# A change to a kernel

A Trainium2 kernel in Tile. Each change is traced through the code before it is run; then its result is given, and at the end why.

## The inputs

From the reference program:

~~~python
D_MODEL = 1024
BATCH = 1
SEQ = 512
DEPTH = 1
MIX_WIDTH = D_MODEL
NSA_WIDTH = MIX_WIDTH // 2
NSA_HEAD_DIM = 64
NSA_HEADS = NSA_WIDTH // NSA_HEAD_DIM
NSA_KV_HEADS = 2
NSA_GROUP = NSA_HEADS // NSA_KV_HEADS
NSA_KV_WIDTH = NSA_KV_HEADS * NSA_HEAD_DIM
CMP_STRIDE = 16
CMP_BLOCK = 2 * CMP_STRIDE
CMP_HIDDEN = 4 * NSA_HEAD_DIM
SEL_BLOCK = 64
N_SELECT = 16
WINDOW = 512
Q_BLOCK = 128
FORCED_SCORE = 1.0e4
MLSTM_WIDTH = MIX_WIDTH - NSA_WIDTH
MLSTM_HEADS = 4
MLSTM_V_DIM = MLSTM_WIDTH // MLSTM_HEADS
MLSTM_QK_DIM = MLSTM_V_DIM // 2
MLSTM_QK_WIDTH = MLSTM_HEADS * MLSTM_QK_DIM
MLSTM_CHUNK = 64
CONV_WIDTH = 4
REL_BUCKETS = 32
REL_MAX_DISTANCE = 128
MEM_TOKENS = 256
XATTN_HEADS = 4
XATTN_HEAD_DIM = D_MODEL // XATTN_HEADS
D_FF = -(-8 * D_MODEL // (3 * 256)) * 256
NORM_EPS = 1e-6
NEG_INF = -1.0e30
IN_WIDTH = sum(IN_SIZES)
IN_OFFSETS = tuple(int(o) for o in np.cumsum(IN_SIZES)[:-1])
kernel_name = 'hymba_nsa_mlstm_hybrid_layer'
~~~

The reference program's inputs, by name, type and shape:

~~~text
x: float32 [1, 512, 1024]
mem: float32 [1, 256, 1024]
rel_bias: float32 [8, 32]
mix_norm_pre: float32 [1, 1024]
w_in: float32 [1, 1024, 2848]
cmp_pos_k: float32 [1, 32, 64]
cmp_pos_v: float32 [1, 32, 64]
cmp_w1_k: float32 [1, 2048, 256]
cmp_w2_k: float32 [1, 256, 64]
cmp_w1_v: float32 [1, 2048, 256]
cmp_w2_v: float32 [1, 256, 64]
conv_w: float32 [1, 4, 512]
conv_b: float32 [1, 512]
mlstm_gate_bias: float32 [1, 2, 4]
mlstm_norm: float32 [1, 512]
w_out: float32 [1, 1024, 1024]
mix_norm_post: float32 [1, 1024]
xattn_norm_pre: float32 [1, 1024]
mem_norm: float32 [1, 1024]
w_xq: float32 [1, 1024, 1024]
w_xkv: float32 [1, 1024, 2048]
w_xo: float32 [1, 1024, 1024]
xattn_norm_post: float32 [1, 1024]
ffn_norm_pre: float32 [1, 1024]
w_gate_up: float32 [1, 1024, 5632]
w_down: float32 [1, 2816, 1024]
ffn_norm_post: float32 [1, 1024]
~~~

## The kernel

This version passes the check below. Parts that the changes do not touch are left out, as marked.

~~~python
import math
from contextlib import ExitStack
import concourse.bass as bass
import concourse.tile as tile
from concourse import mybir
from concourse._compat import with_exitstack
F32 = mybir.dt.float32
F32R = mybir.dt.float32r
AF = mybir.ActivationFunctionType
OP = mybir.AluOpType
AX = mybir.AxisListType
P = 128
S = 512
D = 1024
NT = S // P
KT = D // P
HD = 64
NH = 8
M = 256
FF = 2816
EPS = 1e-6
BIG = 1.0e30
DBG = None
# ... lines 24 to 40 left out
def hybrid_layer(ctx, tc, a, out):
    nc = tc.nc
    ENT = ctx.enter_context
    cst = ENT(tc.tile_pool(name="cst", bufs=1))
    rp = ENT(tc.tile_pool(name="rp", bufs=2))
    wp = ENT(tc.tile_pool(name="wp", bufs=4))
    tp = ENT(tc.tile_pool(name="tp", bufs=6))
    sl = ENT(tc.tile_pool(name="sl", bufs=6))
    gp = ENT(tc.tile_pool(name="gp", bufs=42))
    sm = ENT(tc.tile_pool(name="sm", bufs=1))
    dr = ENT(tc.tile_pool(name="dr", bufs=1, space=bass.MemoryType.DRAM))
    psum = tc.tile_pool(name="psA", bufs=1, space=bass.MemoryType.PSUM, reuse_waits="tile")
    ps = psum.__enter__()
    late = [False]
    BUFS = {"sc": 3, "tr": 2, "pv": 1, "d": 2}
    x, mem = a["x"][0], a["mem"][0]
    def dbg(name, ap):
        if DBG is not None:
            DBG(nc, name, ap)
    def bank(tag, name=None):
        if late[0]:
            return ps.tile([P, 512], F32, tag="b", name=name or "bk_" + tag, bufs=8)
        return ps.tile([P, 512], F32, tag=tag, name=name or "bk_" + tag, bufs=BUFS[tag])
    def slot(shape, dt=F32, name="slot"):
        return sl.tile(shape, dt, tag="S", name=name)
    def gran(shape=(P, 512), dt=F32, name="gran"):
        return gp.tile(list(shape), dt, tag="G", name=name)
    def w4(shape, dt=F32, name="w4"):
        return wp.tile(shape, dt, tag="W", name=name)
    def x4(shape, dt=F32, name="x4"):
        return tp.tile(shape, dt, tag="T", name=name)
    def rawt(shape, name="raw"):
        return rp.tile(shape, F32, tag="raw", name=name)
    def small(shape, name, bufs=2):
        return sm.tile(shape, F32, tag=name, name=name, bufs=bufs)
    def split(hi, lo, src, eng=None, scale=None):
        if scale is None:
            nc.scalar.activation(hi, src, AF.Copy)
            (eng or nc.vector).tensor_tensor(lo, src, hi.bitcast(F32), op=OP.subtract)
        else:
            nc.scalar.activation(hi, src, AF.Copy, scale=scale)
            nc.vector.scalar_tensor_tensor(lo, src, scale, hi.bitcast(F32), op0=OP.mult, op1=OP.subtract)
    def kview(w):
        return w.rearrange("(k p) c -> p k c", p=P)
    w_in = a["w_in"][0]
    wv = kview(w_in)
    cc = cst.tile([P, 257], F32, name="cc")
    nc.scalar.dma_start(cc[:, 0:128], a["consts"][:, 0:128])
    ident, cmask, rowmask = cc[:, 0:128], cc[:, 128:256], cc[:, 256:257]
    mhalf = cst.tile([P, 8], F32, name="mhalf")
    nc.vector.memset(mhalf, -0.5)
    def gain_bc(ap):
        g = [gran(name="gain") for _ in range(2)]
        for n in range(2):
            nc.scalar.dma_start(g[n], ap[:, 512 * n:512 * n + 512].to_broadcast([P, 512]))
        return g
    class Big:
        def __init__(self, name="hT"):
            self.h = [slot([P, 4, 512], F32R, name=name + "h") for _ in range(2)]
            self.l = [slot([P, 4, 512], F32R, name=name + "l") for _ in range(2)]
        def hi(self, k, c0=0, c1=512):
            return self.h[k // 4][:, k % 4, c0:c1]
        def lo(self, k, c0=0, c1=512):
            return self.l[k // 4][:, k % 4, c0:c1]
        def store(self, g, c0, c1, src):
            split(self.h[g][:, :, c0:c1], self.l[g][:, :, c0:c1], src)
    class Fine:
        def __init__(self, name, n=512):
            self.name, self.n, self.t = name, n, {}
        def get(self, k):
            if k not in self.t:
                if self.n == 512:
                    self.t[k] = tuple(gran((P, 512), F32R, name=self.name + q) for q in "hl")
                else:
                    g = gran((P, 2, self.n), F32R, name=self.name)
                    self.t[k] = (g[:, 0, :], g[:, 1, :])
            return self.t[k]
        def hi(self, k, c0=0, c1=None):
            return self.get(k)[0][:, c0:c1 or self.n]
        def lo(self, k, c0=0, c1=None):
            return self.get(k)[1][:, c0:c1 or self.n]
    def rstd_of(ss, n, scale=None):
        e = small([P, n], "rs_e", 4)
        if scale is None:
            nc.vector.tensor_scalar(e, ss, EPS, None, op0=OP.add)
        else:
            nc.vector.tensor_scalar(e, ss, scale, EPS, op0=OP.mult, op1=OP.add)
        r = small([P, n], "rs_r", 4)
        nc.gpsimd.tensor_tensor(r, e, mhalf[:, 0:n], op=OP.pow)
        return r
    def prenorm(xi, i, gain, H, tag="tr"):
        ss = small([P, 1], "ss", 4)
        xn = x4([P, D], name="xn")
        nc.scalar.activation(xn, xi, AF.Square, scale=1.0 / 32.0, accum_out=ss)
        r = rstd_of(ss, 1)
        for g in range(2):
            c = slice(512 * g, 512 * g + 512)
            nc.vector.scalar_tensor_tensor(xn[:, c], xi[:, c], r, gain[g], op0=OP.mult, op1=OP.mult)
            b = bank(tag, "bk_pn")
            for k in range(4):
                kk = 4 * g + k
                nc.tensor.transpose(b[:, 128 * k:128 * k + 128], xn[:, 128 * kk:128 * kk + 128], ident)
            b3 = b.rearrange("p (k t) -> p k t", k=4)
            H.store(g, 128 * i, 128 * i + 128, b3)
    def postnorm(srcs, gain, xi, xo, ss2=None):
        t = x4([P, D], name="pn")
        if ss2 is None:
            ss2 = small([P, 2], "ss2", 4)
            todo = (0, 1)
        else:
            todo = (1,)
        for n in todo:
            nc.scalar.activation(t[:, 512 * n:512 * n + 512], srcs[n], AF.Square, scale=1.0 / 32.0,
                                 accum_out=ss2[:, n:n + 1])
        ss = small([P, 1], "ss", 4)
        nc.vector.tensor_tensor(ss, ss2[:, 0:1], ss2[:, 1:2], op=OP.add)
        r = rstd_of(ss, 1)
        for n in range(2):
            c = slice(512 * n, 512 * n + 512)
            nc.vector.scalar_tensor_tensor(t[:, c], srcs[n], r, gain[n], op0=OP.mult, op1=OP.mult)
            nc.gpsimd.tensor_tensor(xo[:, c], t[:, c], xi[:, c], op=OP.add)
    def mm3(o, wh, wl, xh, xl, start, stop):
        nc.tensor.matmul(o, lhsT=wl, rhs=xh, start=start, stop=False)
        nc.tensor.matmul(o, lhsT=wh, rhs=xl, start=False, stop=False)
        nc.tensor.matmul(o, lhsT=wh, rhs=xh, start=False, stop=stop)
    def dense_T(*args, **kw):
        for _ in dense_tiles(*args, **kw):
            pass
    def dense_tiles(w, c0, nt, X, evac, n=512, tag="d", eng=None):
        raw = rawt([P, KT, 128 * nt])
        nc.sync.dma_start(raw, kview(w)[:, :, c0:c0 + 128 * nt])
        for j in range(nt):
            hi, lo = w4([P, KT, P], F32R, name="whi"), w4([P, KT, P], F32R, name="wlo")
            split(hi, lo, raw[:, :, 128 * j:128 * j + 128], eng)
            b = bank(tag, "bk_dT")
            for k in range(KT):
                mm3(b[:, 0:n], hi[:, k], lo[:, k], X.hi(k), X.lo(k), k == 0, k == KT - 1)
            evac(j, b)
            yield
    def dense_N(w, c0, X, nt, evac, tag="d"):
        banks = [bank(tag, "bk_dN") for _ in range(nt)]
        for g in range(2):
            raw = rawt([P, 4, 512])
            nc.sync.dma_start(raw, kview(w)[:, 4 * g:4 * g + 4, c0:c0 + 512])
            for q in range(2):
                hi, lo = w4([P, 2, 512], F32R, name="whi"), w4([P, 2, 512], F32R, name="wlo")
                split(hi, lo, raw[:, 2 * q:2 * q + 2, :])
                for i in range(nt):
                    for k in range(2):
                        kk = 4 * g + 2 * q + k
                        t = (128 * i, 128 * i + 128)
                        mm3(banks[i], X.hi(kk, *t), X.lo(kk, *t), hi[:, k], lo[:, k], kk == 0, kk == KT - 1)
        for i in range(nt):
            evac(i, banks[i])
    H = Big()
    g_row = gran((1, 2, 256), name="g_row")
    g_row2 = gran((1, 2, 256), name="g_row")
    ones = cst.tile([1, P], F32, name="ones")
    nc.vector.memset(ones, 1.0)
    g_in = []
    for n, g in enumerate((g_row, g_row2)):
        nc.scalar.dma_start(g.rearrange("o a b -> o (a b)"), a["mix_norm_pre"][:, 512 * n:512 * n + 512])
        b = bank("tr", "bk_g")
        nc.tensor.matmul(b, lhsT=ones, rhs=g.rearrange("o a b -> o (a b)"), start=True, stop=True)
        t = gran(name="gain")
        nc.vector.tensor_copy(t, b)
        g_in.append(t)
    gb = cst.tile([P, 8], F32, name="gb")
    nc.scalar.dma_start(gb, a["mlstm_gate_bias"][0].rearrange("(o i) h -> o (i h)", o=1).to_broadcast([P, 8]))
    gt_all = cst.tile([P, NT, 24], F32, name="gt_all")
    gl = cst.tile([P, NT, 8], F32, name="gl")
    vst = [gran((P, 4, P), F32R, name="vst") for _ in range(NT)]
    mvx = []
    wa, wm = [], []
    xin = [None] * NT
    def load_x(i):
        if i % 2 == 0:
            xin[i] = slot([P, 2, D], name="xin")
            xin[i + 1] = xin[i][:, 1, :]
            xin[i] = xin[i][:, 0, :]
        nc.sync.dma_start(xin[i], x[128 * i:128 * i + 128, :])
    def load_a(g):
        raw = rawt([P, 4, 288])
        k = slice(4 * g, 4 * g + 4)
        nc.sync.dma_start(raw[:, :, 0:128], wv[:, k, 896:1024])
        nc.sync.dma_start(raw[:, :, 128:280], wv[:, k, 1152:1304])
        nc.sync.dma_start(raw[:, :, 280:288], wv[:, k, 2328:2336])
        for k in range(4):
            hi, lo = gran((P, 288), F32R, name="wah"), gran((P, 288), F32R, name="wal")
            split(hi, lo, raw[:, k, :])
            wa.append((hi, lo))
    def load_m(g):
        raw = rawt([P, 4, 512])
        nc.sync.dma_start(raw, wv[:, 4 * g:4 * g + 4, 1816:2328])
        for k in range(4):
            hi, lo = gran((P, 512), F32R, name="wmh"), gran((P, 512), F32R, name="wml")
            split(hi, lo, raw[:, k, :])
            wm.append((hi, lo))
    load_x(0)
# ... lines 240 to 270 left out
    rbT = cst.tile([33, NH], F32, name="rbT")
# ... lines 272 to 275 left out
    for c0, c1 in ((0, 512), (512, 640)):
        b = bank("tr", "bk_rb")
        nc.tensor.matmul(b[0:8, 0:c1 - c0], lhsT=rbT, rhs=oh[:, c0:c1], start=True, stop=True)
        nc.scalar.activation(fb[:, c0:c1], b[0:8, 0:c1 - c0], AF.Copy)
    fd = dr.tile([P, NH, 640], F32, name="fd")
    nc.scalar.dma_start(fd.rearrange("p h y -> h p y"), fb.rearrange("h (o y) -> h o y", o=1).to_broadcast([NH, P, 640]))
    nB = {}
    def load_bias(h):
        nB[h] = gran(name="nB")
        nc.sync.dma_start(nB[h], bass.AP(tensor=fd.tensor, offset=fd.offset + 127 + 640 * h,
                                           ap=[[NH * 640 - 1, P], [1, 512]]))
    for h in range(4):
        load_bias(h)
    posT = {}
    for n in ("k", "v"):
        pt = small([16, P], "pt", 1)
        nc.scalar.dma_start(pt, a["cmp_pos_" + n][0].rearrange("(j r) d -> j (r d)", r=2))
        b = bank("tr", "bk_pos")
        nc.tensor.transpose(b[:, 0:16], pt, ident[0:16, 0:16])
        posT[n] = cst.tile([P, 16], F32, name="posT" + n)
        nc.vector.tensor_copy(posT[n], b[:, 0:16])
    Xb = {}
    def ev_kcvc(j, b):
        n = "kv"[j]
        Xb[n] = [gran((P, 8, 64), name="Xb") for _ in range(2)]
        for X in Xb[n]:
            nc.gpsimd.memset(X, 0.0)
        for kv in range(2):
            for r in range(2):
                full = b[64 * kv:64 * kv + 64, :].rearrange("p (b j r) -> p r j b", r=2, j=8)
                pt = posT[n][64 * r:64 * r + 64, :]
                for q in range(2):
                    nc.vector.tensor_tensor(Xb[n][q][64 * r:64 * r + 64, :, 32 * kv:32 * kv + 31],
                                            full[:, r, :, q:q + 31],
                                            pt[:, 8 * q:8 * q + 8].rearrange("p (j o) -> p j o", o=1).to_broadcast([64, 8, 31]),
                                            op=OP.add)
    def stack_k(src, A, B, s):
        nc.scalar.activation(A[0:64], src, AF.Copy, scale=s)
        nc.scalar.activation(A[64:128], src, AF.Copy, scale=s)
        for q in range(2):
            nc.vector.scalar_tensor_tensor(B[64 * q:64 * q + 64], src, s, A[64 * q:64 * q + 64].bitcast(F32),
                                           op0=OP.mult, op1=OP.subtract)
    def stack_q(b, dst, odd, scale):
        r0, r1 = (64, 0) if odd else (0, 64)
        src = b[r0:r0 + 64, :]
        nc.scalar.activation(dst[r0:r0 + 64], src, AF.Copy, scale=scale)
        nc.vector.scalar_tensor_tensor(dst[r1:r1 + 64], src, scale, dst[r0:r0 + 64].bitcast(F32),
                                       op0=OP.mult, op1=OP.subtract)
    kst = {}
    def ev_k(br):
        def f(j, b):
            for kv in range(2):
                A, B = gran((P, 512), F32R, name="kA"), gran((P, 512), F32R, name="kB")
                stack_k(b[64 * kv:64 * kv + 64, :], A, B, 1.0)
                kst[br, kv] = (A, B)
        return f
    qst = {}
    def ev_q(base):
        def f(j, b):
            for o in range(2):
                t = gran((P, 512), F32R, name="qst")
                stack_q(b, t, o, -0.125)
                qst[base + 2 * j + o] = t
        return f
    kcmp = cst.tile([P, 64], F32, name="kcmp")
    vz = cst.tile([P, 2, 4, 64], F32, name="vz")
    nc.gpsimd.memset(vz, 0.0)
    def compress(n):
        w1 = kview(a["cmp_w1_" + n][0])
        hb = [bank("d", "bk_hb") for _ in range(2)]
        for g in range(2):
            raw = rawt([P, 8, 256])
            nc.sync.dma_start(raw, w1[:, 8 * g:8 * g + 8, :])
            for k in range(8):
                kk = 8 * g + k
                for c in range(2):
                    nc.tensor.matmul(hb[c][:, 0:64], lhsT=raw[:, k, 128 * c:128 * c + 128], rhs=Xb[n][g][:, k, :],
                                     start=kk == 0, stop=kk == 15)
        hid = small([P, 2, 64], "hid", 1)
        th = small([P, 2, 64], "th", 1)
        for c in range(2):
            nc.scalar.activation(th[:, c, :], hb[c][:, 0:64], AF.Tanh, scale=0.5)
            nc.vector.scalar_tensor_tensor(hid[:, c, :], th[:, c, :], 1.0, hb[c][:, 0:64], op0=OP.add, op1=OP.mult)
        w2 = small([P, 2, 2, 64], "w2")
        for q in range(2 if n == "k" else 1):
            nc.scalar.dma_start(w2[:, :, q, :], a["cmp_w2_" + n][0].rearrange("(c p) d -> p c d", p=P))
        b = bank("d", "bk_cmp")
        if n == "k":
            for c in range(2):
                nc.tensor.matmul(b[:, 0:64], lhsT=w2[:, c].rearrange("p q d -> p (q d)"), rhs=hid[:, c, :],
                                 start=c == 0, stop=c == 1)
            nc.scalar.activation(kcmp, b[:, 0:64], AF.Copy, scale=0.5)
        else:
            hid4 = gran((P, 4, P), name="hid4")
            nc.vector.tensor_copy(hid4.rearrange("p v (g b) -> p v g b", g=4),
                                  hid.rearrange("p c (v o b) -> p (c v) o b", v=2, o=1).to_broadcast([P, 4, 4, 32]))
            for kv in range(2):
                for c in range(2):
                    nc.tensor.matmul(b[:, 64 * kv:64 * kv + 64], lhsT=hid4[:, 2 * c + kv, :],
                                     rhs=w2[:, c, 0, :], start=c == 0, stop=c == 1)
                for g in range(4):
                    nc.scalar.activation(vz[32 * g:32 * g + 32, kv, g, :], b[32 * g:32 * g + 32, 64 * kv:64 * kv + 64],
                                         AF.Copy, scale=0.5)
    dense_T(w_in, 512, 2, H, ev_kcvc)
# ... lines 380 to 390 left out
    nc.scalar.activation(e_, e_, AF.Exp, scale=-1.0)
# ... lines 392 to 402 left out
    for c, dst in ((0, ir), (4, lr)):
# ... lines 404 to 417 left out
    rd = dr.tile([4, 512], F32, name="rd")
    nc.scalar.dma_start(rd, rr)
    nc.vector.tensor_tensor(ir, ir, br_, op=OP.subtract)
    nc.scalar.activation(mr, mr, AF.Exp, scale=-1.0)
    idx = {}
    ub = cst.tile([P, 14, 4], F32, name="ub")
# ... lines 424 to 442 left out
    pcT = cst.tile([P, NT, P], F32, name="pcT")
    def compressed(kv, i):
        nv = 7 + 8 * i
        n = 4
        h0 = 4 * kv
        b = bank("sc", "bk_pc")
        b3 = b[:, 0:128].rearrange("p (h c) -> p h c", c=32)
        for h in range(n):
            nc.tensor.matmul(b3[:, h, :], lhsT=qst[h0 + h][:, 128 * i:128 * i + 128].bitcast(F32),
                             rhs=kcmp[:, 32 * kv:32 * kv + 32], start=True, stop=True)
        pc = small([P, n, 32], "pc")
        nc.gpsimd.memset(pc, 0.0)
        x0 = 384 - 128 * i + 31
        for h in range(n):
            nc.vector.tensor_tensor(pc[:, h, 0:nv], b3[:, h, 0:nv], nB[h0 + h][:, x0:x0 + 16 * (nv - 1) + 1:16], op=OP.add)
        mn = small([P, n, 1], "mn")
        v = pc[:, :, 0:nv]
        nc.vector.tensor_reduce(mn, v, axis=AX.X, op=OP.min)
        nc.vector.tensor_tensor(v, v, mn.to_broadcast([P, n, nv]), op=OP.subtract)
        nc.scalar.activation(v, v, AF.Exp, scale=-1.0)
        sc = small([P, n, 1], "sc")
        nc.vector.tensor_reduce(sc, v, axis=AX.X, op=OP.add)
        cf = small([P, n, 1], "cf")
        nc.vector.reciprocal(cf, sc)
        nc.vector.tensor_tensor(cf, cf, gates[:, i, h0:h0 + n, 0:1], op=OP.mult)
        if i == 0:
            nc.vector.tensor_scalar(cf, cf, rowmask, None, op0=OP.mult)
        nc.vector.tensor_tensor(v, v, cf.to_broadcast([P, n, nv]), op=OP.mult)
        b = bank("tr", "bk_pcT")
        nc.tensor.transpose(b[:, 0:128], pc.rearrange("p h c -> p (h c)"), ident)
        nc.scalar.activation(pcT[:, i], b[:, 0:128], AF.Copy)
    Y = Fine("yT")
    yr = {}
    def scores(kv, i, pr):
        n = 128 * (i + 1)
        nn = max(n, 256)
        sums = small([P, 2, 2], "sums", 3)
        pt = {}
        for br in range(2):
            for hh in range(2):
                h = 4 * kv + 2 * pr + hh
                b = bank("sc")
                for q in range(2):
                    nc.tensor.matmul(b[:, 0:nn], lhsT=qst[h][:, 128 * i:128 * i + 128], rhs=kst[br, kv][q][:, 0:nn],
                                     start=q == 0, stop=q == 1)
                s = gran(name="s")
                mx = small([P, 1], "mx", 6)
                nc.vector.tensor_tensor_reduce(out=s[:, 0:n], in0=b[:, 0:n], in1=nB[h][:, 384 - 128 * i:384 - 128 * i + n],
                                               scale=1.0, scalar=3.0e38, op0=OP.add, op1=OP.min, accum_out=mx)
                nc.scalar.activation(s[:, 0:n], s[:, 0:n], AF.Exp, bias=mx, scale=-1.0, accum_out=sums[:, br, hh:hh + 1])
                pt[br, hh] = s
        cf = small([P, 2, 2], "acf", 3)
        nc.vector.reciprocal(cf, sums)
        h0 = 4 * kv + 2 * pr
        nc.vector.tensor_tensor(cf, cf, gates[:, i, h0:h0 + 2, 1:3].rearrange("p h r -> p r h"), op=OP.mult)
        for br in range(2):
            for hh in range(2):
                s = pt[br, hh]
                c = cf[:, br, hh:hh + 1]
                if (br, hh) == (1, 0):
                    nc.scalar.activation(s[:, 0:n], s[:, 0:n], AF.Copy, scale=c)
                else:
                    eng = nc.gpsimd if (br, hh) == (1, 1) else nc.vector
                    eng.tensor_scalar(s[:, 0:n], s[:, 0:n], c, None, op0=OP.mult)
        return pt
    def values(kv, i, pr, pt):
        m = i + 1
        pTs = []
        rows = [(br, hh) for br in range(2) for hh in range(2)]
        per = {1: 2, 2: 2}.get(m, 1)
        for r0 in range(0, 4, per):
            br, hh = rows[r0]
            if hh == 0:
                pTs.append([x4([P, m, 2, P], F32R, name="pT" + q) for q in "hl"])
            b = bank("tr")
            for z in range(per):
                for j in range(m):
                    nc.tensor.transpose(b[:, 128 * (m * z + j):128 * (m * z + j) + 128],
                                        pt[br, hh + z][:, 128 * j:128 * j + 128], ident)
            b3 = b[:, 0:128 * m * per].rearrange("p (h j t) -> p j h t", h=per, j=m)
            split(*(t[:, :, hh:hh + per, :] for t in pTs[br]), b3)
        b = bank("pv")
        o = b[:, 0:256].rearrange("p (h t) -> p h t", h=2)
        mms = [(br, j, q) for br in range(2) for j in range(m) for q in range(2)]
        for br, j, q in mms:
            nc.tensor.matmul(o, lhsT=vst[j][:, 2 * br + kv, :], rhs=pTs[br][q][:, j],
                             start=(br, j, q) == mms[0], stop=(br, j, q) == mms[-1])
            if (br, j, q) == mms[0]:
                for hh in range(2):
                    nc.tensor.matmul(o[0:64, hh, :], lhsT=vz[:, kv, 2 * pr + hh, :], rhs=pcT[:, i, :],
                                     start=False, stop=False)
        t1 = small([64, 256], "t1")
        nc.scalar.activation(t1, b[64:128, 0:256], AF.Copy)
        kt = 2 * kv + pr
        if i == 0:
            yr[kt] = gran(name="yr")
        for hh in range(2):
            nc.vector.tensor_tensor(yr[kt][64 * hh:64 * hh + 64, 128 * i:128 * i + 128],
                                    b[0:64, 128 * hh:128 * hh + 128], t1[:, 128 * hh:128 * hh + 128], op=OP.add)
        if i == NT - 1:
            split(Y.hi(kt), Y.lo(kt), yr[kt], nc.gpsimd)
    cw = cst.tile([P, 4, 4], F32, name="cw")
    cb = cst.tile([P, 4], F32, name="cb")
    hn = cst.tile([P, 4], F32, name="hn")
# ... lines 547 to 552 left out
    zc, sg = {}, {}
    def ev_conv(base):
        def f(j, b):
            c = base + j
            u = gran(name="u")
            y = zc[c] = gran(name="zc")
            nc.scalar.activation(u, b, AF.Copy)
            nc.vector.tensor_scalar(y, u, cw[:, c, 3:4], cb[:, c:c + 1], op0=OP.mult, op1=OP.add)
            for w in range(3):
                d = 3 - w
                nc.vector.scalar_tensor_tensor(y[:, d:512], u[:, 0:512 - d], cw[:, c, w:w + 1], y[:, d:512],
                                               op0=OP.mult, op1=OP.add)
            nc.scalar.activation(u, y, AF.Tanh, scale=0.5)
            nc.vector.scalar_tensor_tensor(y, u, 1.0, y, op0=OP.add, op1=OP.mult)
        return f
    def ev_mo(base):
        def f(j, b):
            c = base + j
            sg[c] = gran(name="sg")
            nc.scalar.activation(sg[c], b, AF.Tanh, scale=0.5)
            nc.vector.tensor_scalar(sg[c], sg[c], 1.0, hn[:, c:c + 1], op0=OP.add, op1=OP.mult)
        return f
    class Mem:
        def __init__(self):
            self.t = [[gran((P, 2, M), F32R, name="mem" + q) for q in "hl"] for _ in range(4)]
        def hi(self, k, c0=0, c1=M):
            return self.t[k // 2][0][:, k % 2, c0:c1]
        def lo(self, k, c0=0, c1=M):
            return self.t[k // 2][1][:, k % 2, c0:c1]
        def store(self, g, c0, c1, src):
            for q in range(2):
                split(*(t[:, :, c0:c1] for t in self.t[2 * g + q]), src[:, 2 * q:2 * q + 2, :])
    w_xkv = a["w_xkv"][0]
    Kx = Fine("Kx", M)
    Vx = {}
    def ev_kx(base):
        def f(j, b):
            split(Kx.hi(base + j), Kx.lo(base + j), b[:, 0:M])
        return f
    def ev_vx(c):
        def f(i, b):
            Vx[i, c] = (gran((P, 512), F32R, name="Vh"), gran((P, 512), F32R, name="Vl"))
            split(*Vx[i, c], b)
        return f
    def mem_norm():
        g_mem = gain_bc(a["mem_norm"])
        G = Mem()
        mi = rawt([P, 2, D])
        nc.sync.dma_start(mi, mem.rearrange("(i p) c -> p i c", p=P))
        for i in range(2):
            prenorm(mi[:, i, :], i, g_mem, G)
        return G
    t0s, wid, offs = [0, 128, 256, 256], [512, 384, 256, 256], [0, 512, 896, 1152]
    def mlstm_scores(h):
        o = h % 2
        qm = gran((P, 512), F32R, name="qm")
        kA, kB = gran((P, 512), F32R, name="kmA"), gran((P, 512), F32R, name="kmB")
        stack_q(zc[h // 2], qm, o, 0.5)
        stack_k(zc[2 + h // 2][64 * o:64 * o + 64, :], kA, kB, 0.0625)
        rb = gran(name="rb")
        nc.scalar.dma_start(rb, rd[h:h + 1, :].to_broadcast([P, 512]))
        dg = gran((P, NT, P), name="dg")
        nc.gpsimd.tensor_tensor(dg, rb.rearrange("p (i t) -> p i t", i=NT),
                                cmask.rearrange("p (o t) -> p o t", o=1).to_broadcast([P, NT, P]), op=OP.add)
        sh, so = slot([P, 1408], F32R, name="sh"), slot([P, 1408], F32R, name="so")
        for j in range(NT):
            b = bank("sc", "bk_ms")
            n = wid[j]
            for q in range(2):
                nc.tensor.matmul(b[:, 0:n], lhsT=(kA, kB)[q][:, 128 * j:128 * j + 128], rhs=qm[:, t0s[j]:512],
                                 start=q == 0, stop=q == 1)
            W = gran(name="W")
            if j == 3:
                nc.gpsimd.memset(W[:, 0:128], 0.0)
            for i in range(j, NT):
                src = dg[:, j, :] if i == j else rb[:, 128 * i:128 * i + 128]
                c = 128 * i - t0s[j]
                nc.scalar.activation(W[:, c:c + 128], src, AF.Exp, bias=ub[:, idx[i, j], h:h + 1])
            nc.vector.tensor_tensor(W[:, 0:n], W[:, 0:n], b[:, 0:n], op=OP.mult)
            c = slice(offs[j], offs[j] + n)
            split(sh[:, c], so[:, c], W[:, 0:n], nc.gpsimd)
        return sh, so
    def mlstm_out(h, sT):
        hnat = gran((P, NT, P), name="hnat")
        ss = small([P, NT], "mss")
        for i in range(NT):
            b = bank("pv" if i % 2 else "tr", "bk_mn")
            for j in range(i + 1):
                c = offs[j] + 128 * i - t0s[j]
                for q in range(2):
                    nc.tensor.matmul(b[:, 0:258], lhsT=sT[q][:, c:c + 128], rhs=mvx[j // 2][:, j % 2, h, :],
                                     start=j == 0 and q == 0, stop=j == i and q == 1)
            dn = small([P, 1], "dn", 4)
# ... lines 646 to 648 left out
            t1 = small([P, P], "mt1")
            nc.scalar.activation(t1, b[:, 128:256], AF.Copy, scale=dn)
            nc.vector.scalar_tensor_tensor(hnat[:, i, :], b[:, 0:128], dn, t1, op0=OP.mult, op1=OP.add)
            nc.scalar.activation(t1, hnat[:, i, :], AF.Square, accum_out=ss[:, i:i + 1])
        r = rstd_of(ss, NT, 1.0 / 128.0)
        b = bank("tr", "bk_mt")
        for i in range(NT):
            nc.vector.tensor_scalar(hnat[:, i, :], hnat[:, i, :], r[:, i:i + 1], None, op0=OP.mult)
            nc.tensor.transpose(b[:, 128 * i:128 * i + 128], hnat[:, i, :], ident)
        ym = gran(name="ym")
        nc.vector.tensor_tensor(ym, b, sg[h], op=OP.mult)
        split(Y.hi(4 + h), Y.lo(4 + h), ym, nc.gpsimd)
    def rest():
        pool = nc.gpsimd
        yield from dense_tiles(w_in, 1304, 2, H, ev_conv(0), eng=pool)
        yield from dense_tiles(w_in, 1560, 2, H, ev_conv(2), eng=pool)
        yield from dense_tiles(w_in, 256, 2, H, ev_q(4), eng=pool)
        yield from dense_tiles(w_in, 2336, 2, H, ev_mo(0), eng=pool)
        yield from dense_tiles(w_in, 2336 + 256, 2, H, ev_mo(2), eng=pool)
        prev = None
        for h in range(4):
            sT = mlstm_scores(h)
            yield
            if prev:
                mlstm_out(*prev)
                yield
            prev = (h, sT)
        mlstm_out(*prev)
    more = rest()
    units = [(kv, i, pr) for kv in range(2) for i in range(NT) for pr in range(2)]
    prev = None
    for n, u in enumerate(units):
        if u[2] == 0:
            compressed(u[0], u[1])
        if n == 6:
            for h in range(4, NH):
                load_bias(h)
        pt = scores(*u)
        if prev:
            values(*prev[0], prev[1])
        prev = (u, pt)
        next(more, None)
    values(*prev[0], prev[1])
    for _ in more:
        pass
    G = mem_norm()
    psum.__exit__(None, None, None)
    ps = ENT(tc.tile_pool(name="psB", bufs=8, space=bass.MemoryType.PSUM, reuse_waits="tile"))
    late[0] = True
    g_post = gain_bc(a["mix_norm_post"])
    g_pre = gain_bc(a["xattn_norm_pre"])
    x1 = [slot([P, 2, D], name="x1") for _ in range(2)]
    for i in range(2):
        nc.scalar.dma_start(x1[i], x[256 * i:256 * i + 256, :].rearrange("(i p) c -> p i c", p=P))
    def res(i):
        return x1[i // 2][:, i % 2, :]
    w_out = a["w_out"][0]
    first = {}
    def ev_first(i, b):
        t = gran(name="yo")
        ss2 = small([P, 2], "ss2", 4)
        nc.scalar.activation(t, b, AF.Square, scale=1.0 / 32.0, accum_out=ss2[:, 0:1])
        nc.scalar.activation(t, b, AF.Copy)
        first[i] = (t, ss2)
    H2 = Big()
    def ev_second(i, b):
        t, ss2 = first[i]
        postnorm([t, b], g_post, res(i), res(i), ss2)
        prenorm(res(i), i, g_pre, H2)
    dense_N(w_out, 0, Y, NT, ev_first)
    dense_N(w_out, 512, Y, NT, ev_second)
    for c in range(2):
        dense_N(w_xkv, D + 512 * c, G, 2, ev_vx(c))
    for c in range(4):
        dense_T(w_xkv, 256 * c, 2, G, ev_kx(2 * c), n=M)
    Qx, Ox = Fine("Qx"), Fine("Ox")
    def ev_qx(base):
        def f(j, b):
            split(Qx.hi(base + j), Qx.lo(base + j), b, scale=-0.0625)
        return f
    def xhead(h):
        pT = [x4([P, 2, 512], F32R, name="xpT" + q) for q in "hl"]
        for i2 in range(2):
            b = bank("sc", "bk_xs")
            for z in range(2):
                t = (256 * i2 + 128 * z, 256 * i2 + 128 * z + 128)
                o = b[:, 256 * z:256 * z + 256]
                for d in range(2):
                    mm3(o, Qx.hi(2 * h + d, *t), Qx.lo(2 * h + d, *t), Kx.hi(2 * h + d), Kx.lo(2 * h + d), d == 0, d == 1)
            mn = small([P, 2], "xmn", 3)
            nc.vector.tensor_reduce(mn, b.rearrange("p (z m) -> p z m", z=2), axis=AX.X, op=OP.min)
            s = gran((P, 2, M), name="xs")
            su = small([P, 2], "xsu", 3)
            for z in range(2):
                nc.scalar.activation(s[:, z, :], b[:, 256 * z:256 * z + 256], AF.Exp, bias=mn[:, z:z + 1], scale=-1.0,
                                     accum_out=su[:, z:z + 1])
            rc = small([P, 2], "xrc", 3)
            nc.vector.reciprocal(rc, su)
            b = bank("tr", "bk_xt")
            for z in range(2):
                nc.vector.tensor_scalar(s[:, z, :], s[:, z, :], rc[:, z:z + 1], None, op0=OP.mult)
                for mt in range(2):
                    c = 256 * mt + 128 * z
                    nc.tensor.transpose(b[:, c:c + 128], s[:, z, 128 * mt:128 * mt + 128], ident)
            b3 = b.rearrange("p (m t) -> p m t", m=2)
            split(*(t[:, :, 256 * i2:256 * i2 + 256] for t in pT), b3)
        for d in range(2):
            b = bank("pv", "bk_xo")
            for mt in range(2):
                c = 256 * h + 128 * d
                vh, vl = (v[:, c % 512:c % 512 + 128] for v in Vx[mt, c // 512])
                mm3(b, vh, vl, pT[0][:, mt], pT[1][:, mt], mt == 0, mt == 1)
            split(Ox.hi(2 * h + d), Ox.lo(2 * h + d), b)
    w_xq = a["w_xq"][0]
    for h in range(4):
        dense_T(w_xq, 256 * h, 2, H2, ev_qx(2 * h))
        xhead(h)
    g_post2 = gain_bc(a["xattn_norm_post"])
    g_pre2 = gain_bc(a["ffn_norm_pre"])
    w_xo = a["w_xo"][0]
    H3 = Big()
    def ev_second2(i, b):
        t, ss2 = first[i]
        postnorm([t, b], g_post2, res(i), res(i), ss2)
        prenorm(res(i), i, g_pre2, H3)
    dense_N(w_xo, 0, Ox, NT, ev_first)
    dense_N(w_xo, 512, Ox, NT, ev_second2)
    NF = FF // P
    Gf = Fine("gT")
    for k in range(2):
        gs = x4([P, 2, 512], F32R, name="gT")
        Gf.t[NF - 2 + k] = (gs[:, 0, :], gs[:, 1, :])
    w_gu = a["w_gate_up"][0]
    for f in range(NF // 2):
        sil = {}
        def kg(j, b):
            sil[j] = gran(name="sil")
            nc.scalar.activation(sil[j], b, AF.Silu)
        def ku(j, b):
            t = sil[j]
            nc.vector.tensor_tensor(t, t, b, op=OP.mult)
            k = 2 * f + j
            split(Gf.hi(k), Gf.lo(k), t, nc.gpsimd)
        dense_T(w_gu, 256 * f, 2, H3, kg)
        dense_T(w_gu, FF + 256 * f, 2, H3, ku)
    g_post3 = gain_bc(a["ffn_norm_post"])
    wd = kview(a["w_down"][0])
    bk = [[bank("b", "bk_ff") for _ in range(2)] for _ in range(NT)]
    LAST = 2
    tail = []
    for g in range(NF // 2):
        raw = rawt([P, 2, D])
# ... lines 801 to 822 left out
_INS = ['x', 'mem', 'rel_bias', 'mix_norm_pre', 'w_in', 'cmp_pos_k', 'cmp_pos_v', 'cmp_w1_k', 'cmp_w2_k', 'cmp_w1_v',
        'cmp_w2_v', 'conv_w', 'conv_b', 'mlstm_gate_bias', 'mlstm_norm', 'w_out', 'mix_norm_post', 'xattn_norm_pre',
        'mem_norm', 'w_xq', 'w_xkv', 'w_xo', 'xattn_norm_post', 'ffn_norm_pre', 'w_gate_up', 'w_down', 'ffn_norm_post']
def build(inputs):
    import numpy as np
    import concourse.bacc as bacc
    nc = bacc.Bacc("TRN2", target_bir_lowering=False, num_devices=1)
    arrays, args = {}, {}
    for name in _INS + ["consts"]:
        v = np.ascontiguousarray(inputs[name] if name != "consts" else host_constants())
        arrays[f"in_{name}_dram"] = v
        args[name] = nc.dram_tensor(f"in_{name}_dram", v.shape, mybir.dt.from_np(v.dtype), kind="ExternalInput").ap()
    o = nc.dram_tensor("out_0_dram", (1, S, D), F32, kind="ExternalOutput").ap()
    with tile.TileContext(nc, schedule_with_timeline_sim=True) as tc:
        hybrid_layer(tc, args, o)
    return nc, arrays
def kernel(**inputs):
    from concourse.bass_utils import run_bass_kernel_spmd
    nc, arrays = build(inputs)
    r = run_bass_kernel_spmd(nc, [arrays], core_ids=[0])
    return r.results[0]["out_0_dram"]
~~~

## The check

Each version is built for the chip and then run in the instruction-level simulator with its race detector on. The run must end, and the outputs must be finite and agree with the reference within bounds. A version can fail by a data race, a semaphore race, a deadlock, NaN or inf, wrong values, a read of memory that it has not written, or a refusal by the build. The simulator fills memory that was never written with NaN and refuses most reads of bytes that still belong to an earlier tile. Tile gives a tile its slot at its first write; tiles of one tag take their slots in the order in which the code first writes them, while other ready work may be reordered; a deadlock over slots is found when the kernel is built.

## Change 1, to the kernel above

~~~diff
--- before.py
+++ after.py
@@ -44,27 +44,29 @@
     cst = ENT(tc.tile_pool(name="cst", bufs=1))
     rp = ENT(tc.tile_pool(name="rp", bufs=2))
     wp = ENT(tc.tile_pool(name="wp", bufs=4))
-    tp = ENT(tc.tile_pool(name="tp", bufs=6))
+    tp = ENT(tc.tile_pool(name="tp", bufs=4))
     sl = ENT(tc.tile_pool(name="sl", bufs=6))
-    gp = ENT(tc.tile_pool(name="gp", bufs=42))
+    yp = ENT(tc.tile_pool(name="yp", bufs=16))
+    gp = ENT(tc.tile_pool(name="gp", bufs=24))
     sm = ENT(tc.tile_pool(name="sm", bufs=1))
     dr = ENT(tc.tile_pool(name="dr", bufs=1, space=bass.MemoryType.DRAM))
     psum = tc.tile_pool(name="psA", bufs=1, space=bass.MemoryType.PSUM, reuse_waits="tile")
     ps = psum.__enter__()
-    late = [False]
     BUFS = {"sc": 3, "tr": 2, "pv": 1, "d": 2}
     x, mem = a["x"][0], a["mem"][0]
     def dbg(name, ap):
         if DBG is not None:
             DBG(nc, name, ap)
     def bank(tag, name=None):
-        if late[0]:
-            return ps.tile([P, 512], F32, tag="b", name=name or "bk_" + tag, bufs=8)
         return ps.tile([P, 512], F32, tag=tag, name=name or "bk_" + tag, bufs=BUFS[tag])
     def slot(shape, dt=F32, name="slot"):
         return sl.tile(shape, dt, tag="S", name=name)
     def gran(shape=(P, 512), dt=F32, name="gran"):
         return gp.tile(list(shape), dt, tag="G", name=name)
+    def ygran(shape=(P, 512), dt=F32, name="y"):
+        return yp.tile(list(shape), dt, tag="Y", name=name)
+    def sgran(shape=(P, 512), dt=F32, name="s"):
+        return gp.tile(list(shape), dt, tag="s", name=name, bufs=7)
     def w4(shape, dt=F32, name="w4"):
         return wp.tile(shape, dt, tag="W", name=name)
     def x4(shape, dt=F32, name="x4"):
@@ -90,7 +92,7 @@
     mhalf = cst.tile([P, 8], F32, name="mhalf")
     nc.vector.memset(mhalf, -0.5)
     def gain_bc(ap):
-        g = [gran(name="gain") for _ in range(2)]
+        g = [sgran(name="gain") for _ in range(2)]
         for n in range(2):
             nc.scalar.dma_start(g[n], ap[:, 512 * n:512 * n + 512].to_broadcast([P, 512]))
         return g
@@ -105,12 +107,12 @@
         def store(self, g, c0, c1, src):
             split(self.h[g][:, :, c0:c1], self.l[g][:, :, c0:c1], src)
     class Fine:
-        def __init__(self, name, n=512):
-            self.name, self.n, self.t = name, n, {}
+        def __init__(self, name, n=512, take=None):
+            self.name, self.n, self.t, self.take = name, n, {}, take or gran
         def get(self, k):
             if k not in self.t:
                 if self.n == 512:
-                    self.t[k] = tuple(gran((P, 512), F32R, name=self.name + q) for q in "hl")
+                    self.t[k] = tuple(self.take((P, 512), F32R, name=self.name + q) for q in "hl")
                 else:
                     g = gran((P, 2, self.n), F32R, name=self.name)
                     self.t[k] = (g[:, 0, :], g[:, 1, :])
@@ -193,8 +195,8 @@
         for i in range(nt):
             evac(i, banks[i])
     H = Big()
-    g_row = gran((1, 2, 256), name="g_row")
-    g_row2 = gran((1, 2, 256), name="g_row")
+    g_row = sgran((1, 2, 256), name="g_row")
+    g_row2 = sgran((1, 2, 256), name="g_row")
     ones = cst.tile([1, P], F32, name="ones")
     nc.vector.memset(ones, 1.0)
     g_in = []
@@ -202,7 +204,7 @@
         nc.scalar.dma_start(g.rearrange("o a b -> o (a b)"), a["mix_norm_pre"][:, 512 * n:512 * n + 512])
         b = bank("tr", "bk_g")
         nc.tensor.matmul(b, lhsT=ones, rhs=g.rearrange("o a b -> o (a b)"), start=True, stop=True)
-        t = gran(name="gain")
+        t = sgran(name="gain")
         nc.vector.tensor_copy(t, b)
         g_in.append(t)
     gb = cst.tile([P, 8], F32, name="gb")
@@ -233,7 +235,7 @@
         raw = rawt([P, 4, 512])
         nc.sync.dma_start(raw, wv[:, 4 * g:4 * g + 4, 1816:2328])
         for k in range(4):
-            hi, lo = gran((P, 512), F32R, name="wmh"), gran((P, 512), F32R, name="wml")
+            hi, lo = ygran((P, 512), F32R, name="wmh"), ygran((P, 512), F32R, name="wml")
             split(hi, lo, raw[:, k, :])
             wm.append((hi, lo))
     load_x(0)
@@ -281,7 +283,7 @@
     nc.scalar.dma_start(fd.rearrange("p h y -> h p y"), fb.rearrange("h (o y) -> h o y", o=1).to_broadcast([NH, P, 640]))
     nB = {}
     def load_bias(h):
-        nB[h] = gran(name="nB")
+        nB[h] = ygran(name="nB")
         nc.sync.dma_start(nB[h], bass.AP(tensor=fd.tensor, offset=fd.offset + 127 + 640 * h,
                                            ap=[[NH * 640 - 1, P], [1, 512]]))
     for h in range(4):
@@ -309,40 +311,41 @@
                                             full[:, r, :, q:q + 31],
                                             pt[:, 8 * q:8 * q + 8].rearrange("p (j o) -> p j o", o=1).to_broadcast([64, 8, 31]),
                                             op=OP.add)
-    def stack_k(src, A, B, s):
-        nc.scalar.activation(A[0:64], src, AF.Copy, scale=s)
-        nc.scalar.activation(A[64:128], src, AF.Copy, scale=s)
-        for q in range(2):
-            nc.vector.scalar_tensor_tensor(B[64 * q:64 * q + 64], src, s, A[64 * q:64 * q + 64].bitcast(F32),
-                                           op0=OP.mult, op1=OP.subtract)
-    def stack_q(b, dst, odd, scale):
-        r0, r1 = (64, 0) if odd else (0, 64)
-        src = b[r0:r0 + 64, :]
-        nc.scalar.activation(dst[r0:r0 + 64], src, AF.Copy, scale=scale)
-        nc.vector.scalar_tensor_tensor(dst[r1:r1 + 64], src, scale, dst[r0:r0 + 64].bitcast(F32),
+    def dup(A, src, s=1.0):
+        for r in (0, 64):
+            nc.scalar.activation(A[r:r + 64], src, AF.Copy, scale=s)
+    def stack_q(src, dst, hi, scale):
+        lo = 64 - hi
+        nc.scalar.activation(dst[hi:hi + 64], src, AF.Copy, scale=scale)
+        nc.vector.scalar_tensor_tensor(dst[lo:lo + 64], src, scale, dst[hi:hi + 64].bitcast(F32),
                                        op0=OP.mult, op1=OP.subtract)
     kst = {}
     def ev_k(br):
         def f(j, b):
+            A = [ygran((P, 512), F32R, name="kA") for kv in range(2)]
+            B = ygran((P, 512), F32R, name="kB")
             for kv in range(2):
-                A, B = gran((P, 512), F32R, name="kA"), gran((P, 512), F32R, name="kB")
-                stack_k(b[64 * kv:64 * kv + 64, :], A, B, 1.0)
-                kst[br, kv] = (A, B)
+                dup(A[kv], b[64 * kv:64 * kv + 64, :])
+            for kv in range(2):
+                r = slice(64 * kv, 64 * kv + 64)
+                nc.vector.tensor_tensor(B[r], b[r, :], A[kv][r].bitcast(F32), op=OP.subtract)
+            kst[br] = (A, B)
         return f
     qst = {}
     def ev_q(base):
         def f(j, b):
             for o in range(2):
                 t = gran((P, 512), F32R, name="qst")
-                stack_q(b, t, o, -0.125)
-                qst[base + 2 * j + o] = t
+                h = base + 2 * j + o
+                stack_q(b[64 * o:64 * o + 64, :], t, 64 * (h // 4), -0.125)
+                qst[h] = t
         return f
     kcmp = cst.tile([P, 64], F32, name="kcmp")
     vz = cst.tile([P, 2, 4, 64], F32, name="vz")
     nc.gpsimd.memset(vz, 0.0)
     def compress(n):
         w1 = kview(a["cmp_w1_" + n][0])
-        hb = [bank("d", "bk_hb") for _ in range(2)]
+        hb = [bank("tr", "bk_hb") for _ in range(2)]
         for g in range(2):
             raw = rawt([P, 8, 256])
             nc.sync.dma_start(raw, w1[:, 8 * g:8 * g + 8, :])
@@ -359,7 +362,7 @@
         w2 = small([P, 2, 2, 64], "w2")
         for q in range(2 if n == "k" else 1):
             nc.scalar.dma_start(w2[:, :, q, :], a["cmp_w2_" + n][0].rearrange("(c p) d -> p c d", p=P))
-        b = bank("d", "bk_cmp")
+        b = bank("pv", "bk_cmp")
         if n == "k":
             for c in range(2):
                 nc.tensor.matmul(b[:, 0:64], lhsT=w2[:, c].rearrange("p q d -> p (q d)"), rhs=hid[:, c, :],
@@ -471,7 +474,7 @@
         b = bank("tr", "bk_pcT")
         nc.tensor.transpose(b[:, 0:128], pc.rearrange("p h c -> p (h c)"), ident)
         nc.scalar.activation(pcT[:, i], b[:, 0:128], AF.Copy)
-    Y = Fine("yT")
+    Y = Fine("yT", take=ygran)
     yr = {}
     def scores(kv, i, pr):
         n = 128 * (i + 1)
@@ -482,10 +485,12 @@
             for hh in range(2):
                 h = 4 * kv + 2 * pr + hh
                 b = bank("sc")
-                for q in range(2):
-                    nc.tensor.matmul(b[:, 0:nn], lhsT=qst[h][:, 128 * i:128 * i + 128], rhs=kst[br, kv][q][:, 0:nn],
-                                     start=q == 0, stop=q == 1)
-                s = gran(name="s")
+                t = slice(128 * i, 128 * i + 128)
+                r = slice(64 * kv, 64 * kv + 64)
+                A, B = kst[br]
+                nc.tensor.matmul(b[:, 0:nn], lhsT=qst[h][:, t], rhs=A[kv][:, 0:nn], start=True, stop=False)
+                nc.tensor.matmul(b[:, 0:nn], lhsT=qst[h][r, t], rhs=B[r, 0:nn], start=False, stop=True)
+                s = sgran()
                 mx = small([P, 1], "mx", 6)
                 nc.vector.tensor_tensor_reduce(out=s[:, 0:n], in0=b[:, 0:n], in1=nB[h][:, 384 - 128 * i:384 - 128 * i + n],
                                                scale=1.0, scalar=3.0e38, op0=OP.add, op1=OP.min, accum_out=mx)
@@ -603,12 +608,18 @@
             prenorm(mi[:, i, :], i, g_mem, G)
         return G
     t0s, wid, offs = [0, 128, 256, 256], [512, 384, 256, 256], [0, 512, 896, 1152]
+    km = {}
     def mlstm_scores(h):
         o = h % 2
         qm = gran((P, 512), F32R, name="qm")
-        kA, kB = gran((P, 512), F32R, name="kmA"), gran((P, 512), F32R, name="kmB")
-        stack_q(zc[h // 2], qm, o, 0.5)
-        stack_k(zc[2 + h // 2][64 * o:64 * o + 64, :], kA, kB, 0.0625)
+        r = slice(64 * o, 64 * o + 64)
+        kA = gran((P, 512), F32R, name="kmA")
+        stack_q(zc[h // 2][r], qm, 64 * o, 0.5)
+        dup(kA, zc[2 + h // 2][r], 0.0625)
+        if o == 0:
+            km["B"] = gran((P, 512), F32R, name="kmB")
+        kB = km["B"]
+        nc.vector.scalar_tensor_tensor(kB[r], zc[2 + h // 2][r], 0.0625, kA[r].bitcast(F32), op0=OP.mult, op1=OP.subtract)
         rb = gran(name="rb")
         nc.scalar.dma_start(rb, rd[h:h + 1, :].to_broadcast([P, 512]))
         dg = gran((P, NT, P), name="dg")
@@ -618,9 +629,9 @@
         for j in range(NT):
             b = bank("sc", "bk_ms")
             n = wid[j]
-            for q in range(2):
-                nc.tensor.matmul(b[:, 0:n], lhsT=(kA, kB)[q][:, 128 * j:128 * j + 128], rhs=qm[:, t0s[j]:512],
-                                 start=q == 0, stop=q == 1)
+            c = slice(128 * j, 128 * j + 128)
+            nc.tensor.matmul(b[:, 0:n], lhsT=kA[:, c], rhs=qm[:, t0s[j]:512], start=True, stop=False)
+            nc.tensor.matmul(b[:, 0:n], lhsT=kB[r, c], rhs=qm[r, t0s[j]:512], start=False, stop=True)
             W = gran(name="W")
             if j == 3:
                 nc.gpsimd.memset(W[:, 0:128], 0.0)
@@ -636,7 +647,7 @@
         hnat = gran((P, NT, P), name="hnat")
         ss = small([P, NT], "mss")
         for i in range(NT):
-            b = bank("pv" if i % 2 else "tr", "bk_mn")
+            b = bank("tr", "bk_mn")
             for j in range(i + 1):
                 c = offs[j] + 128 * i - t0s[j]
                 for q in range(2):
@@ -651,7 +662,7 @@
             nc.vector.scalar_tensor_tensor(hnat[:, i, :], b[:, 0:128], dn, t1, op0=OP.mult, op1=OP.add)
             nc.scalar.activation(t1, hnat[:, i, :], AF.Square, accum_out=ss[:, i:i + 1])
         r = rstd_of(ss, NT, 1.0 / 128.0)
-        b = bank("tr", "bk_mt")
+        b = bank("pv", "bk_mt")
         for i in range(NT):
             nc.vector.tensor_scalar(hnat[:, i, :], hnat[:, i, :], r[:, i:i + 1], None, op0=OP.mult)
             nc.tensor.transpose(b[:, 128 * i:128 * i + 128], hnat[:, i, :], ident)
@@ -661,8 +672,8 @@
     def rest():
         pool = nc.gpsimd
         yield from dense_tiles(w_in, 1304, 2, H, ev_conv(0), eng=pool)
+        yield from dense_tiles(w_in, 256, 2, H, ev_q(4), eng=pool)
         yield from dense_tiles(w_in, 1560, 2, H, ev_conv(2), eng=pool)
-        yield from dense_tiles(w_in, 256, 2, H, ev_q(4), eng=pool)
         yield from dense_tiles(w_in, 2336, 2, H, ev_mo(0), eng=pool)
         yield from dense_tiles(w_in, 2336 + 256, 2, H, ev_mo(2), eng=pool)
         prev = None
@@ -677,24 +688,34 @@
     more = rest()
     units = [(kv, i, pr) for kv in range(2) for i in range(NT) for pr in range(2)]
     prev = None
+    done = 0
     for n, u in enumerate(units):
         if u[2] == 0:
             compressed(u[0], u[1])
-        if n == 6:
+        if n == 7:
             for h in range(4, NH):
                 load_bias(h)
         pt = scores(*u)
         if prev:
             values(*prev[0], prev[1])
         prev = (u, pt)
-        next(more, None)
+        if 10 * (n + 1) // 15 > done and done < 10:
+            done += 1
+            next(more, None)
     values(*prev[0], prev[1])
+    for _ in range(10 - done):
+        next(more)
+    G = mem_norm()
+    kx = (t for c in range(4) for t in dense_tiles(w_xkv, 256 * c, 2, G, ev_kx(2 * c), n=M))
     for _ in more:
+        next(kx, None)
+    for _ in kx:
         pass
-    G = mem_norm()
     psum.__exit__(None, None, None)
-    ps = ENT(tc.tile_pool(name="psB", bufs=8, space=bass.MemoryType.PSUM, reuse_waits="tile"))
-    late[0] = True
+    psum = tc.tile_pool(name="psB", bufs=1, space=bass.MemoryType.PSUM, reuse_waits="tile")
+    ps = psum.__enter__()
+    BUFS.clear()
+    BUFS.update({"b": 4, "tr": 2, "d": 2})
     g_post = gain_bc(a["mix_norm_post"])
     g_pre = gain_bc(a["xattn_norm_pre"])
     x1 = [slot([P, 2, D], name="x1") for _ in range(2)]
@@ -715,13 +736,11 @@
         t, ss2 = first[i]
         postnorm([t, b], g_post, res(i), res(i), ss2)
         prenorm(res(i), i, g_pre, H2)
-    dense_N(w_out, 0, Y, NT, ev_first)
-    dense_N(w_out, 512, Y, NT, ev_second)
+    dense_N(w_out, 0, Y, NT, ev_first, "b")
+    dense_N(w_out, 512, Y, NT, ev_second, "b")
     for c in range(2):
         dense_N(w_xkv, D + 512 * c, G, 2, ev_vx(c))
-    for c in range(4):
-        dense_T(w_xkv, 256 * c, 2, G, ev_kx(2 * c), n=M)
-    Qx, Ox = Fine("Qx"), Fine("Ox")
+    Qx, Ox = Fine("Qx", take=ygran), Fine("Ox", take=ygran)
     def ev_qx(base):
         def f(j, b):
             split(Qx.hi(base + j), Qx.lo(base + j), b, scale=-0.0625)
@@ -729,7 +748,7 @@
     def xhead(h):
         pT = [x4([P, 2, 512], F32R, name="xpT" + q) for q in "hl"]
         for i2 in range(2):
-            b = bank("sc", "bk_xs")
+            b = bank("b", "bk_xs")
             for z in range(2):
                 t = (256 * i2 + 128 * z, 256 * i2 + 128 * z + 128)
                 o = b[:, 256 * z:256 * z + 256]
@@ -737,7 +756,7 @@
                     mm3(o, Qx.hi(2 * h + d, *t), Qx.lo(2 * h + d, *t), Kx.hi(2 * h + d), Kx.lo(2 * h + d), d == 0, d == 1)
             mn = small([P, 2], "xmn", 3)
             nc.vector.tensor_reduce(mn, b.rearrange("p (z m) -> p z m", z=2), axis=AX.X, op=OP.min)
-            s = gran((P, 2, M), name="xs")
+            s = sgran((P, 2, M), name="xs")
             su = small([P, 2], "xsu", 3)
             for z in range(2):
                 nc.scalar.activation(s[:, z, :], b[:, 256 * z:256 * z + 256], AF.Exp, bias=mn[:, z:z + 1], scale=-1.0,
@@ -753,7 +772,7 @@
             b3 = b.rearrange("p (m t) -> p m t", m=2)
             split(*(t[:, :, 256 * i2:256 * i2 + 256] for t in pT), b3)
         for d in range(2):
-            b = bank("pv", "bk_xo")
+            b = bank("b", "bk_xo")
             for mt in range(2):
                 c = 256 * h + 128 * d
                 vh, vl = (v[:, c % 512:c % 512 + 128] for v in Vx[mt, c // 512])
@@ -771,10 +790,12 @@
         t, ss2 = first[i]
         postnorm([t, b], g_post2, res(i), res(i), ss2)
         prenorm(res(i), i, g_pre2, H3)
-    dense_N(w_xo, 0, Ox, NT, ev_first)
-    dense_N(w_xo, 512, Ox, NT, ev_second2)
+    dense_N(w_xo, 0, Ox, NT, ev_first, "b")
+    dense_N(w_xo, 512, Ox, NT, ev_second2, "b")
     NF = FF // P
     Gf = Fine("gT")
+    for k in range(8):
+        Gf.t[k] = tuple(ygran((P, 512), F32R, name="gT" + q) for q in "hl")
     for k in range(2):
         gs = x4([P, 2, 512], F32R, name="gT")
         Gf.t[NF - 2 + k] = (gs[:, 0, :], gs[:, 1, :])
@@ -782,18 +803,21 @@
     for f in range(NF // 2):
         sil = {}
         def kg(j, b):
-            sil[j] = gran(name="sil")
+            sil[j] = sgran(name="sil")
             nc.scalar.activation(sil[j], b, AF.Silu)
         def ku(j, b):
             t = sil[j]
             nc.vector.tensor_tensor(t, t, b, op=OP.mult)
             k = 2 * f + j
             split(Gf.hi(k), Gf.lo(k), t, nc.gpsimd)
-        dense_T(w_gu, 256 * f, 2, H3, kg)
-        dense_T(w_gu, FF + 256 * f, 2, H3, ku)
+        dense_T(w_gu, 256 * f, 2, H3, kg, tag="b")
+        dense_T(w_gu, FF + 256 * f, 2, H3, ku, tag="b")
     g_post3 = gain_bc(a["ffn_norm_post"])
     wd = kview(a["w_down"][0])
-    bk = [[bank("b", "bk_ff") for _ in range(2)] for _ in range(NT)]
+    psum.__exit__(None, None, None)
+    ps = ENT(tc.tile_pool(name="psC", bufs=1, space=bass.MemoryType.PSUM, reuse_waits="tile"))
+    BUFS["f"] = 8
+    bk = [[bank("f", "bk_ff") for _ in range(2)] for _ in range(NT)]
     LAST = 2
     tail = []
     for g in range(NF // 2):
~~~

### Trace

1. Hunks in order.
 - Pools: `tp` 6→4, new `yp` (tag Y, 16), `gp` 42→24, plus tag `s` (7) inside `gp`. `late` goes.
 - Gains and `g_row` move to `s`; `wm`, `nB`, `kA`/`kB`, Y, Qx, Ox and eight `gT` pairs move to Y.
 - `stack_k` becomes `dup`, and `stack_q` places its high part by kv.
 - `kst[br]` holds two A tiles and one shared B; the second score matmul has K=64. The mLSTM change is alike, through `km["B"]`.
 - `compress` takes `tr`/`pv`; `mlstm_out` takes `tr`, then `pv`.
 - `rest()` is reordered, bias loads move to n==7, `done` paces the work, and `mem_norm` and Kx are interleaved with mLSTM.
 - PSUM becomes psA, psB (b 4, tr 2, d 2), psC (f 8).

2. Numerics. For h in 0..3 the high part sits at 64*(h//4)=0, and for 4..7 at 64. `A[kv]` is [khi;khi], so the first matmul gives qhi·khi + qlo·khi. With `r = slice(64*kv, ...)`, `qst[h][r]` is qhi and `B[r]` is klo of that kv. Only qlo·klo is lost, second order in the split residue. `compressed` contracts all 128 rows against `kcmp`, whose halves are equal through the doubled `w2`, so the half order is irrelevant.

3. Does any read of B meet unwritten rows? `ev_k` writes both halves. In mLSTM, head 0 writes and reads `kB[0:64]`; head 1 writes and reads 64:128 of the same tile. Head 2 takes a new tile, and heads 2 and 3 repeat this. `stack_q(..., 64 * o, 0.5)` puts qhi in rows r, matching `qm[r]`. All reads are covered.

4. Operand legality. In `ev_q`, `src` is PSUM at 64*o and in1 is SBUF at `hi`: only one SBUF tensor input, so the quadrant hazard needs more. In mLSTM both SBUF inputs start at 64*o, the same quadrant. `ev_k` subtracts SBUF from PSUM at equal partitions. K=64 operands start at 0 or 64 on both sides, legal row positions.

5. Can the K=128 and K=64 writes into one bank collide? The Trainium skill's PSUM page describes collisions for different row tiles of one tiling mode. Here the pair is the full array and a 64-row part overlapping it, not two disjoint row tiles. Matmuls complete in program order by the TensorE page. `start=True` covers all columns, then `start=False` adds the same columns. No failure follows.

6. Y tag. `wm`: 2·4·2=16, exactly full. Then nB 4 + two branches of 3 =10. At n==7, nB 4..7 make 14; values(6) writes one Y pair, 16. values(7) adds two at n=8, after scores(7), the last reader of nB 0..3, which frees four. Then nB 4 + kst 6 + Y 4 =14; values(14) gives 16; values(15) comes after the last scores. mLSTM brings Y to 16.
 Qx/Ox: head 3 holds Ox 12 + Qx 4 =16, and Qx's last read precedes the `bk_xo` matmuls that feed the new Ox writes. The `gT` pairs are 16 after Ox is consumed.

7. Does `bufs=7` on `s` deadlock? Code order writes four tiles in `scores(u)` before `values(prev)` reads the previous four: eight wanted. The eighth `tensor_tensor_reduce` waits for a release. The previous `pt[0,0]` is released by transposes that need only already scaled data, `ident` and a `tr` bank. `tr` banks are held by `compressed(u)`, which needs no s tile, or by earlier values splits. Its T tile is not needed for the transpose itself. The eighth sc bank is third-rotation and its matmul writes no s tile. So the transposes are ready work and may pass the blocked write; no cycle closes. In the first unit the `g_in` gains are already consumed by prenorm.

8. T at 4. values uses four pT (m ≤ 4, 4 KiB each); the next unit's four wait on this unit's value matmuls, which precede them. postnorm plus prenorm take two. xhead takes two.

9. Pacing. 10(n+1)//15 steps at n=1,2,4,5,7,8,10,11,13,14: ten. Steps 3 and 4 (n=4,5) are `ev_q(4)`, so qst 4..7 exist before n=8. `10 - done` is 0, so the unguarded `next` never runs.

10. G tag at 24. Setup: wa 16 + vst 4 =20. Around n=5: vst 4, qst 8, zc 2, yr 2 =16. Late: vst 4, qst 4, zc 4, sg 4, yr 2 =18.
 After values: zc 4, sg 4, mem 8 =16. Head 0 adds qm, kmA, kmB, rb, dg and W: 22. Head 1 with Kx 1: 17+5+W=23. Head 2: zc 2, sg 3, mem 8, Kx 3 =16, plus 6 =22. Head 3: zc 2, sg 2, mem 8, Kx 5 =17, plus 6 =23. At the end Kx 8, mem 8.
 w_out: 16 + yo 4 =20. Vx: yo is dead, 8+8+8=24, exact. FFN: 22−8−2=12 pairs=24, with sil in `s`; exact.

11. Gains in `s`: g_mem 2, g_post 2, g_pre 2 =6, under seven; xs comes after they die. Later g_post2 and g_pre2 are 4.

12. PSUM. psA is 3+2+1+2=8. `compress` holds two `tr` and one `pv`, whose earlier users finish first. `mlstm_out` rotates `tr`, and Kx uses `d`. psB is 4+2+2=8: dense_N with nt=4 passes "b", Vx takes two `d`, prenorm `tr`, xhead b/tr, FFN b. No printed late call asks for `sc` or `pv`. psC opens with eight `f` after psB closes.

13. Space: main pools are S 48, W 16, raw 16, T 16, gp 62, yp 32 =190 KiB against 188 before. Printed `sm` tiles come to about 9.2 KB and `cst` about 7 KB. That is near 208 KiB by roughly 2 KB, but lines 240-275, 392-442 and 547-552 may add constants, so the total cannot be formed; the growth is 2048 bytes.

14. Lines 801 to 822 are left out; whether the tail needs more than two T tiles beside the held `gs` pair cannot be seen. The lines 380 to 390 that call `ev_k` and `ev_q` are likewise unseen.

15. Weighing: no certain fault. Riskiest is the eighth `s` tile against seven slots, closed by `values` transposes needing nothing behind that write; next are the exact counts 16 and 24 and the 2 KiB growth. A pass is forecast; the residual risk is a slot deadlock or a space refusal.

Verdict before the run: it passes the check (chance of passing: 73 in 100).

### Result

The version passed the check.

## Why change 1 passed

A near version deadlocked:

~~~text
DeadlockException: Deadlock detected!
Tile yo_3803 (needed by I-3805, InstActivation from kernel.py::731) is waiting for a slot of tag 's' of pool 'gp' (bufs=7); all of that tag's slots are held by gain_3655, gain_3656, gain_3659, gain_3660, yo_3791, yo_3795, yo_3799.
Tile whi_3871 (needed by I-3873, InstActivation from kernel.py::80) is waiting for a slot of tag 'W' of pool 'wp' (bufs=4); all of that tag's slots are held by whi_3813, whi_3841, wlo_3814, wlo_3842.
[cut]
~~~

From that version to this one:

~~~diff
--- before.py
+++ after.py
@@ -727,5 +727,5 @@
     first = {}
     def ev_first(i, b):
-        t = sgran(name="yo")
+        t = gran(name="yo")
         ss2 = small([P, 2], "ss2", 4)
         nc.scalar.activation(t, b, AF.Square, scale=1.0 / 32.0, accum_out=ss2[:, 0:1])
~~~

The easiest place to break is the first `w_out` pass. `ev_first` keeps four `yo` tiles until `ev_second` reads them, while the gains from `gain_bc` now sit in tag `s` of seven slots. `g_post` and `g_pre` hold four of those, so only three `yo` would fit. The passing version keeps `t = gran(name="yo")`: tag `G` then holds mem 8, Kx 8 and yo 4, that is 20 of 24.

The near version wrote `t = sgran(name="yo")`. Its message lists exactly four `gain` and three `yo` tiles as holders, with `yo_3803` waiting.

The rule comes from the code and the message: a slot is freed only after its tile's last access, here a reader. Here that reader is `postnorm([t, b], g_post, ...)`, and it needs a bank that the second `dense_N` has finished. That call needs all four `b` banks (`"b": 4`), and the fourth is freed only by `ev_first` for i=3, which needs the fourth `yo`. The `W` line of the message is likely the same cycle: the second call's `whi` and `wlo` tiles wait for matmuls into that bank, so `whi_3871` gets no slot.

With `yo` in `G`, all four banks are evacuated and the second pass can run.

The trace in hindsight. The forecast was right. Step 10 decided it with "16 + yo 4 =20", and step 11 counted the gains in `s` at six under seven, with no `yo` among them. Step 15 ranked the eighth `s` tile of `scores` as riskiest; the near version shows that the `yo` home was a tighter point, which the trace counted but did not single out. The pass settles the slot doubts of steps 6 to 8 and 10, the space doubt of step 13 and the `tail` doubt of step 14, as far as the build and simulator go. Steps 13 and 14 rested on left-out lines. Step 5, a 64-row matmul after a 128-row one into the same bank, is not run on a chip.

To carry over. When long-lived tiles such as gains move into a small shared tag, add every tile kept from one pass to the next at that point, and check whether the reader that frees them needs a PSUM bank that only the blocked writer's evacuation can free.
